# A change to a kernel

A Trainium2 kernel in raw Bass. Each change is traced through the code before it is run; then its result is given, and at the end why.

## The inputs

From the reference program:

~~~python
D_MODEL = 1024
BATCH = 1
SEQ = 128
DEPTH = 4
DEC_BATCH = 1
DEC_SEQ = 256
PAST_LEN = 128
GRID_W = 64
N_MIXERS = 3
N_HEADS = 16
N_KV_HEADS = 4
HEAD_DIM = 64
Q_PER_KV = N_HEADS // N_KV_HEADS
QKV_DIM = (N_HEADS + 2 * N_KV_HEADS) * HEAD_DIM
WINDOW = 128
BLOCK = 128
ROPE_THETA = 10000.0
MLA_HEADS = 16
MLA_Q_LORA = 384
MLA_KV_LORA = 256
MLA_NOPE = 64
MLA_ROPE = 32
MLA_V = 64
N_EXPERTS = 16
N_GROUPS = 4
EXPERTS_PER_GROUP = N_EXPERTS // N_GROUPS
TOP_K = 2
D_EXPERT = 256
EPS = 1e-6
N_LAYERS_A = (DEPTH + 2) // 3
N_LAYERS_B = (DEPTH + 1) // 3
N_LAYERS_C = DEPTH // 3
kernel_name = 'hybrid_dit_prefix_denoise_step'
~~~

The reference program's inputs, by name, type and shape:

~~~text
x_prompt: float32 [1, 128, 1024]
x_sample: float32 [1, 256, 1024]
cache_swa_k: float32 [1, 2, 128, 4, 64]
cache_swa_v: float32 [1, 2, 128, 4, 64]
cache_qkn_k: float32 [1, 1, 128, 4, 64]
cache_qkn_v: float32 [1, 1, 128, 4, 64]
cache_mla_ckv: float32 [1, 1, 128, 256]
cache_mla_kpe: float32 [1, 1, 128, 32]
c: float32 [1, 1024]
c_ctx: float32 [1024]
w_mod: float32 [4, 1024, 6144]
b_mod: float32 [4, 6144]
norm_mix: float32 [4, 1024]
norm_ffn: float32 [4, 1024]
swa_wqkv: float32 [2, 1024, 1536]
swa_wo: float32 [2, 1024, 1024]
swa_sink: float32 [2, 16]
qkn_wqkv: float32 [1, 1024, 1536]
qkn_wo: float32 [1, 1024, 1024]
qkn_qnorm: float32 [1, 64]
qkn_knorm: float32 [1, 64]
mla_wdq: float32 [1, 1024, 384]
mla_qnorm: float32 [1, 384]
mla_wuq: float32 [1, 384, 1536]
mla_wdkv: float32 [1, 1024, 288]
mla_kvnorm: float32 [1, 256]
mla_wukv: float32 [1, 256, 2048]
mla_wo: float32 [1, 1024, 1024]
w_router: float32 [1024, 16]
router_bias: float32 [16]
moe_w_gate: float32 [4, 16, 1024, 256]
moe_w_up: float32 [4, 16, 1024, 256]
moe_w_down: float32 [4, 16, 256, 1024]
final_norm: float32 [1024]
~~~

## The kernel

This version passes the check below. Parts that the changes do not touch are left out, as marked.

~~~python
from contextlib import ExitStack
import numpy as np
import concourse.bass as bass
from concourse import mybir
F32 = mybir.dt.float32
U32 = mybir.dt.uint32
BF16 = mybir.dt.bfloat16
ALU = mybir.AluOpType
ACT = mybir.ActivationFunctionType
AX = mybir.AxisListType
P = 128
D = 1024
KC = D // P
DEPTH = 4
# ... lines 15 to 18 left out
NT = NB * P
H, G, DH = 16, 4, 64
E, DE = 16, 256
UC = 256
R = 8
TILE = 32
FIXED = 4
WIDE, NARROW = 3 * TILE, 2 * TILE
LARGE = 4
SIZES = [NARROW] * FIXED + [WIDE] * LARGE + [NARROW] * (E - FIXED - LARGE)
STARTS = [sum(SIZES[:i]) for i in range(E)]
SLOTS = sum(SIZES)
BLOCKS = SLOTS // P
LATE = 2
STORED = BLOCKS - LATE
FURTHER = NT - NARROW
PASSES = -(-FURTHER // P)
STEPS = PASSES * E
SLOT_ROWS = SLOTS + E * FURTHER
VC = 704
QKV_ORDER = (4, 0, 1, 2, 3, 5)
ROPED = (5, 10, 12, 17)
GATE_UP = ((0, 1), (2, 3), (8, 9), (10, 11))
DOWN = (4, 5, 6, 7, 12)
BIG = 1e6
NONE = 1024.0
SLOT_COUNT = 15
MLA_Q, MLA_KV, ROPE, DQK = 384, 256, 32, 96
EPS = 1e-6
NEG = -2.0 ** 100
def host_constants():
    tokens = np.arange(256)
    row, col = (tokens // 64).astype(np.float32), (tokens % 64).astype(np.float32)
    def rope(d):
        quarter = d // 4
        inv = np.float32(10000.0) ** (-np.arange(quarter, dtype=np.float32) / np.float32(quarter))
        ang = np.concatenate([row[:, None] * inv, col[:, None] * inv], axis=-1).astype(np.float32)
        both = np.stack([np.cos(ang), np.sin(ang)], axis=1).astype(np.float32)
        return both.reshape(2, P, d).transpose(1, 0, 2)
    r, c = np.arange(P)[:, None], np.arange(P)[None, :]
    masks = np.stack([np.where(c <= r, 0.0, NEG), np.where(c >= r, 0.0, NEG)], axis=1)
    first = np.tile(np.concatenate([np.arange(16, 0, -1), np.arange(4, 0, -1)])[None], (P, 1))
    out = dict(ident=np.eye(P), masks=masks.reshape(P, 2 * P), rope64=rope(64).reshape(P, 128),
               rope32=rope(32).reshape(P, 64), first=first,
               before=r < c, slot_no=np.tile(np.arange(LATE * P)[None], (P, 1)), quarters=r % 32 == np.arange(E)[None],
               ebase=np.tile(np.array(STARTS)[None], (P, 1)), ecap=np.tile(np.array(SIZES)[None], (P, 1)),
               erest=np.tile(FURTHER * np.arange(E)[None], (P, 1)),
               beyond=np.concatenate([r + P * np.arange(PASSES)[None],
                                      np.where(r + P * np.arange(PASSES)[None] < FURTHER,
                                               r + P * np.arange(PASSES)[None], BIG)], axis=1))
    return {k: np.ascontiguousarray(v, dtype=np.float32) for k, v in out.items()}
def mixer_units(L):
    if KINDS[L] < 2:
        return [("qkv", u) for u in QKV_ORDER] + [("wo", u) for u in range(4)]
# ... lines 73 to 90 stand in the diff
    return QKV_ORDER if KINDS[L] < 2 else range(4)
def opening(L):
    steps = []
    for b in range(NB):
        steps += [("norm", b)] + [("unit", u) for u in projections(L)[2 * b:2 * b + 2]]
    return steps
def opened_units(L):
    return mixer_units(L)[:len(projections(L))]
def tile_place(n):
    return max(i for i in range(E) if STARTS[i] <= n * TILE)
def block_places(blk):
    return [tile_place(4 * blk + t) for t in range(4)]
def first_block(i):
    return STARTS[i] // P
def last_block(i):
    return (STARTS[i] + SIZES[i] - 1) // P
def ends_in(blk):
    return [i for i in range(E) if last_block(i) == blk]
PROJ_LANES = {"dq": (3.5, 1.8), "dkv": (3.5, 0.7)}
ATT_SPAN = (56.0, 45.0, 101.0, 56.0)
LOAD_SPAN, LOAD_SPAN_MOE, AHEAD = 2.45, 2.9, 16
def unit_times():
    begin, end, mark = {}, {}, {}
    def run(key, now, span):
        begin[key], end[key] = now, now + span
        return now + span
    def run_mods(units, now):
        for key in units:
            now = run(key, now, 0.95)
        return now
    run_mods([("mod", 0, v, q) for v in range(2) for q in range(4)], 25.0)
    now = 38.0
    for L in range(DEPTH):
        mods, opened = mod_units(L), opened_units(L)
        now = run_mods(mods["first"], now + 3.0)
        for i, (name, u) in enumerate(opened):
            now += 3.0 if i in (2, 4) else 0.0
            begin[name, L, u] = now
            now += PROJ_LANES[name][u] if name in PROJ_LANES else 3.45
        for name, u in opened:
            now += 2 * PROJ_LANES[name][u] if name in PROJ_LANES else 6.9
            end[name, L, u] = now
            now = run_mods(mods.get((name, u), []), now)
        if KINDS[L] == 2:
            now += 12.0
            for name, u in mixer_units(L)[len(opened):-4]:
                now = run_mods(mods[name, u], run((name, L, u), now, 7.5))
            for u in range(2):
                end["ukv", L, u] = now + ATT_SPAN[L] * (1 + 2 * u) / 4 + 6.0
        else:
            now += 9.0
        mark["turned", L] = now
        mark["heads", L] = now = now + ATT_SPAN[L]
        for u in range(4):
            begin["wo", L, u], end["wo", L, u] = now + 1.0 + 3.6 * u, now + 33.6 + 3.6 * u
        mark["mixed_in", L] = now + 45.0
        at = run_mods(mods["route"][:4], now + 52.0)
        run_mods(mods["route"][4:], at + 3.0)
        mark["held", L] = now + 68.0
        now += 75.0
        for e in range(E):
            for part in ("moe_g", "moe_u"):
                begin[part, L, e], end[part, L, e] = now + 12.05 * first_block(e), now + 12.05 * last_block(e) + 7.4
            begin["moe_d", L, e] = now + 12.05 * first_block(e) + 18.3
            end["moe_d", L, e] = now + 12.05 * last_block(e) + 22.8
        now += 12.05 * BLOCKS + 19.0
        mark["summed", L] = now
    return begin, end, mark
def phase_of(key):
# ... lines 160 to 165 stand in the diff
    if name in ("moe_g", "moe_u"):
        pairs = ((0, 1), (2, 3), (8, 9), (10, 11)) + (((4, 5),) if key[2] >= FIXED else ())
        return [pair if name == "moe_g" else pair[1:] for pair in pairs]
    if name == "moe_d":
        late = (13,) if last_block(key[2]) < BLOCKS - 3 else tuple(range(6)) + (8, 9, 10, 11) if key[2] >= E - FIXED else ()
        return [(slot,) for slot in (6, 7, 12) + late]
    if name == "wo":
        return [(slot,) for slot in (4, 5, 6, 7)]
    if phase == "route":
        return [(2,), (3,), (12,)] if key[2] == 0 and key[3] < 3 else [(slot,) for slot in (4, 5, 6, 7, 13)]
    if name == "ukv":
        return [(slot,) for slot in (0, 1, 2, 3)]
    if name == "mod" and key[2] < 2:
        return [(slot,) for slot in range(R)]
    return [(slot,) for slot in tuple(range(R)) + ((9, 13, 14) if KINDS[L] < 2 else (13, 14))]
def home_opens(slot, phase, mark):
    L, part = phase
    if part == "moe":
        late = {13: "mixed_in", 8: "heads", 9: "heads", 12: "heads"}
        if slot in (10, 11):
            return mark["turned" if KINDS[L] < 2 else "heads", L]
        return mark[late[slot], L] if slot in late else 0.0
    if part == "route":
        return mark["mixed_in", L] if slot == 13 else mark["heads", L] if slot == 12 else 0.0
    return mark["summed", L - 1] if part == "main" and slot in (9, 13, 14) and L > 0 else 0.0
def plan_ring():
    begin, end, mark = unit_times()
    waiting = sorted(begin, key=lambda key: (begin[key], end[key]))
    place, order, fills, free_at, now = {}, [], [0] * SLOT_COUNT, [0.0] * SLOT_COUNT, 0.0
    def opens(key):
        name, phase = key[0], phase_of(key)
        if name[:3] == "moe" and key[2] >= FIXED:
            return mark["held", phase[0]]
        return 0.0
    def choice(key):
        if key[0] == "moe_u":
            return None
        phase = phase_of(key)
        free = {home: max(max(free_at[s], home_opens(s, phase, mark)) for s in home) for home in homes(key)}
        best = min(free, key=free.get)
        at = max(free[best], opens(key))
        safe = [k for k in waiting if k != key and not (key[0] == "moe_g" and k == ("moe_u",) + key[1:])]
        return (at, best) if not safe or at <= min(begin[k] for k in safe) else None
    def take(key, slot):
        place[key] = (slot, fills[slot])
        fills[slot] += 1
        free_at[slot] = end[key]
        order.append(key)
        waiting.remove(key)
    while waiting:
        found = []
        for n, key in enumerate(waiting[:AHEAD]):
            c = choice(key)
            if c:
                found.append((max(c[0], now), n, key, c[1]))
        at, _, key, home = min(found)
# ... lines 222 to 227 left out
def plan_jobs():
    order = [("cond", "v"), ("gains", "v")]
    alt = "va"
    for L in range(DEPTH):
        part = "qkv" if KINDS[L] < 2 else "lat"
        for n, (what, at) in enumerate(opening(L)):
# ... lines 234 to 264 left out
    for n, (key, eng) in enumerate(order):
# ... lines 266 to 269 left out
def build(nc, A):
# ... lines 271 to 273 left out
    with ctx:
# ... lines 275 to 315 left out
        before = sb("before", [P, P])
# ... lines 317 to 347 left out
        over_f = sb("over_f", [1, 2 * DEPTH + 3])
        over = ctx.enter_context(nc.sbuf_tensor("over", [1, 2 * DEPTH + 3], U32))
        ov_f = sb("ov_f", [P, 4])
        ov_idx = ctx.enter_context(nc.sbuf_tensor("ov_idx", [P, 2], U32))
        m_all = nc.dram_tensor("m_all", [DEPTH * 6, 4, 32, UC], F32).ap()
# ... lines 353 to 356 left out
        qkv = work[:, 0:NB * 1536].rearrange("p (b n) -> p b n", b=NB)
# ... lines 358 to 365 left out
        late = [xn[:, k, 0:NB * LATE * P].rearrange("p (b n) -> p b n", b=NB) for k in range(2)]
# ... lines 367 to 404 left out
        mod_stored, mod_copied, mod_cols_in = [sem("mod_stored0"), sem("mod_stored1")], sem("mod_copied"), sem("mod_cols_in")
# ... lines 406 to 461 left out
        def phases_to(L, part):
            parts = ("main", "route", "moe")
            return [(l, q) for l in range(L + 1) for q in parts if l < L or parts.index(q) <= parts.index(part)]
        def mod_at(L, v):
            return 6 * L + v
# ... lines 467 to 470 left out
        def wait_mod_stored(eng, L, v):
            n = mod_at(L, v) + 1
# ... lines 473 to 478 left out
        def last_reader_of(key):
            if key[0] in ("qkv", "wo", "uq") and key[3] == 2:
# ... lines 481 to 489 left out
        CHUNKS = {L: ([range(H)] if KINDS[L] < 2 else [range(4 * c, 4 * c + 4) for c in range(4)])
                  for L in range(DEPTH)}
# ... lines 492 to 505 left out
        def dest(key):
            ps = job_bank(key)
            if key[0] == "qkv":
                _, L, u, b = key
                if u < 4:
                    return qkv[:, b, u * UC:(u + 1) * UC], ps[:, 0:UC]
                if u == 4:
                    return (qkv[:, b, 1024:1536].rearrange("p (g t d) -> p g t d", g=G, t=2),
# ... lines 514 to 522 left out
            if key[0] == "uq":
                _, L, u, b = key
                return qkv[:, b, u * 512:(u + 1) * 512], ps[:, :]
# ... lines 526 to 538 left out
        def further_passes(eng, L, step, after=None, blocks=None, ahead=None):
            eng.wait_ge(over_ready, L + 1)
            flag = eng.value_load(over[0:1, L:L + 1], min_val=0, max_val=1)
            with eng.If(flag > 0):
                if blocks is not None:
                    eng.wait_ge(y_full, blocks)
                gone = eng.value_load(over[0:1, DEPTH + L:DEPTH + L + 1], min_val=0, max_val=STEPS * (DEPTH - 1))
# ... lines 546 to 557 left out
        def unit_heads(u):
            n = UC if u < 4 else 2 * UC
            return qkv[:, :, u * UC:u * UC + n], squares[:, 0:NB * n].rearrange("p (b n) -> p b n", b=NB)
# ... lines 561 to 565 left out
        def _(sp):
# ... lines 567 to 603 left out
            def fill_weight(key):
                name, L, u = key
                s = STACK[L]
                if name == "qkv":
# ... lines 608 to 640 left out
            def fill_next(key):
# ... lines 642 to 645 left out
                if key[0] == "mod":
# ... lines 647 to 652 left out
            for L in range(DEPTH):
                until = ring_order.index(last_expert[L]) + 1
                for key in ring_order[at:until]:
                    fill_next(key)
                    if key == ("mod", 0, 1, 3):
# ... lines 658 to 668 left out
        def _(pool):
# ... lines 670 to 685 left out
            def load_gate(L, g):
                v = (2, 5)[g]
                wait_mod_stored(pool, L, v)
                for c in range(2):
                    pool.dma_start(gbc[:, g, c, :].rearrange("p (t n) -> p t n", t=4),
                                   m_all[mod_at(L, v), :, c, :].partition_broadcast(P)).then_inc(gate_in[g], 16)
            def load_columns(L, s):
# ... lines 693 to 695 left out
                src = m_all[mod_at(L, 3 * s):mod_at(L, 3 * s) + 2, :, 0:2, :].rearrange(
# ... lines 697 to 701 left out
            link(nc.gpsimd.memset(ones[:, :], 1.0))
            pool.sem_inc(ys_free, 2)
            pool.sem_inc(ov_done, 1)
            last_slot, last_stored = pool.to_reg(SLOT_ROWS - 1), pool.to_reg(STORED * P - 1)
            last_token = pool.to_reg(NT - 1)
            link(nc.gpsimd.memset(no_id[:, :], 0))
            nc.gpsimd.memset(ov_id[:, :], 0)
            pool.dma_start(ids.rearrange("(p n) o -> p (n o)", p=P), no_id[:, :]).then_inc(ids_zeroed, 16)
            last_beyond = pool.to_reg(E * FURTHER - 1)
            def rows_at(ap):
                return bass.IndirectOffsetOnAxis(ap=ap, axis=0)
            def norm_power(n, b):
                pool.wait_ge(sumsq, 3 * n + b + 1)
                rms_power(small[:, b:b + 1], small[:, 4 + b:5 + b], D, rstd_ready)
            nsq = 0
            for L in range(DEPTH):
                s, kind = STACK[L], KINDS[L]
                for b in range(NB):
                    norm_power(2 * L, b)
                if L > 0:
                    pool.wait_ge(x_moe_v, 3 * L)
                if KINDS[L] < 2:
                    ck, cv = (("cache_swa_k", "cache_swa_v"), ("cache_qkn_k", "cache_qkn_v"))[KINDS[L]]
                    for dup in range(2):
                        pool.dma_start(kc[:, :, dup, :], A[ck][0, s]).then_inc(cache_in, 16)
                    pool.dma_start(Vg[:, 3, :], A[cv][0, s].rearrange("t g d -> t (g d)")).then_inc(cache_in, 16)
                if KINDS[L] == 1:
                    for i, u in enumerate(QKV_ORDER[:5]):
                        n = NB * (4 if u < 4 else 8)
                        pool.wait_ge(head_ms, i + 1)
                        rms_power(small[:, 8:8 + n], small[:, 32:32 + n], DH, head_rstd)
                    pool.wait_ge(qk_ready, 1)
                if KINDS[L] == 2:
                    pool.dma_start(ckv[:, 3, 0:256], A["cache_mla_ckv"][0, s]).then_inc(cache_in, 16)
                    link(nc.gpsimd.memset(kpe[:, :, :], 0.0))
                    pool.dma_start(kpe[:, 3, 64:96], A["cache_mla_kpe"][0, s]).then_inc(cache_in, 16)
                    pool.wait_ge(lat_sq, 1)
                    rms_power(small[:, 8:14], small[:, 14:20], 1, lat_rstd)
                if kind < 2:
                    sk, sv = (("state_swa_k", "state_swa_v"), ("state_qkn_k", "state_qkn_v"))[kind]
                    wait_evacuated(pool, ("qkv", L, 4, 0), ("qkv", L, 5, 0))
                    pool.dma_start(A[sk][0, s], qkv[:, 0, 1024:1536].rearrange("p (g t d) -> p g t d", g=G, t=2)
                                   [:, :, 0, :]).then_inc(states, 16)
                    pool.dma_start(A[sv][0, s].rearrange("t g d -> t (g d)"), Vg[:, 0, :]).then_inc(states, 16)
                else:
                    pool.wait_ge(roped_v, ROPED[L] - 1)
                    pool.dma_start(A["state_mla_ckv"][0, s], ckv[:, 0, 0:256]).then_inc(states, 16)
                    pool.dma_start(A["state_mla_kpe"][0, s], kpe[:, 0, 64:96]).then_inc(states, 16)
                if L == 0:
                    wait_evacuated(pool, *[("qkv", L, u, b) for u in range(6) for b in range(NB)])
                    link(nc.gpsimd.memset(xg[:, 0, :], 0.0))
                    for blk in range(STORED):
                        pool.dma_start(y_slots[blk * P:(blk + 1) * P, :], xg[:, 0, :]).then_inc(y_zeroed, 16)
                pool.wait_ge(slot_used[13], released(13, *phases_to(L, "main")))
# ... lines 756 to 762 stand in the diff
                        pool.wait_ge(wo_mul, g + 1)
                        xs = x[:, b, u * UC:(u + 1) * UC]
                        nc.gpsimd.tensor_tensor(xs, xs, wo_tmp[:, g % 4, :], ALU.add).then_inc(x_mixed, 1)
                    norm_power(2 * L + 1, b)
                pool.wait_ge(x_mixed, 12 * L + 12)
                pool.wait_ge(states, 32 * (L + 1))
# ... lines 769 to 774 stand in the diff
                def block_in(blk):
                    if blk > 2:
                        pool.wait_ge(xT_full, BLOCKS * L + blk - 1)
                    nc.gpsimd.indirect_dma_start(xg[:, blk % 2, :], None, h_rows, rows_at(id_of[:, blk:blk + 1]),
                                                 bounds_check=last_token, oob_is_err=False).then_inc(g_in[blk % 2], 16)
                def stored_at(blk):
                    return 16 * ((STORED + 1 - blk % 2) // 2 * L + blk // 2 + 1)
                def block_out(blk):
                    pool.wait_ge(y_lo, BLOCKS * L + blk + 2)
                    pool.wait_ge(y_hi, BLOCKS * L + blk + 2)
                    pool.wait_ge(outs_ready, 2 * L + 1 + (blk > 2))
                    nc.gpsimd.indirect_dma_start(y_slots, rows_at(out_of[:, blk:blk + 1]), ys[:, blk % 2, :], None,
                                                 bounds_check=last_stored, oob_is_err=False).then_inc(y_out[blk % 2], 16)
                def stored(blk):
                    pool.wait_ge(y_out[blk % 2], stored_at(blk))
                    pool.sem_inc(ys_free, 1)
                if L == 0:
                    pool.wait_ge(y_zeroed, 16 * STORED)
                block_in(1)
                block_in(2)
                pool.sem_inc(near_issued, 1)
                if L > 0:
                    pool.wait_ge(comb_full, 6 * L)
                    pool.sem_inc(ys_free, LATE)
                for blk in range(STORED):
                    if blk in (0, 4):
                        pool.wait_ge(far_ids, 2 * L + 1 + blk // 4)
                    if blk + 3 < BLOCKS:
                        block_in(blk + 3)
                    block_out(blk)
                    if blk > 0:
                        stored(blk - 1)
                    if blk == 2 and L < DEPTH - 1:
                        load_columns(L + 1, 0)
                stored(STORED - 1)
                pool.wait_ge(late_turned, 2 * (L + 1))
                pool.wait_ge(slot_used[13], released(13, *phases_to(L, "moe")))
                for b in range(NB):
                    if b == 2:
                        pool.wait_ge(y_hi, BLOCKS * (L + 1) + 1)
                    for k, (dst, landed) in enumerate(((y_first, first_in), (y_second, second_in))):
                        nc.gpsimd.indirect_dma_start(dst[b], None, y_slots, rows_at(row_of[:, k, b:b + 1]),
                                                     bounds_check=last_stored, oob_is_err=False).then_inc(landed[b], 16)
                def ids_by_slot(gone):
                    pool.wait_ge(ids_zeroed, 16)
                    pool.sem_inc(ov_issued, 1)
                    for b in range(NB):
                        for k in range(2):
                            nc.gpsimd.indirect_dma_start(ids, rows_at(row_of[:, k, b:b + 1]), own_id[:, b:b + 1],
                                                         None, bounds_check=last_slot,
                                                         oob_is_err=False).then_inc(ids_out, 16)
                    pool.wait_ge(ids_out, pool.snap(gone * 2 + 96))
                    pool.sem_inc(ov_issued, 1)
                def step(n, q, e):
                    pool.wait_ge(ov_idx_ready, n + 1)
# ... lines 830 to 850 left out
            pool.wait_ge(x_moe_v, 3 * DEPTH - 2)
            pool.dma_start(gbc[:, 0, 0, :], A["final_norm"].partition_broadcast(P)).then_inc(x_in, 16)
            for b in range(NB):
                norm_power(2 * DEPTH, b)
            for b in range(NB):
                pool.wait_ge(xn_ready, 3 * 2 * DEPTH + b + 1)
# ... lines 857 to 859 left out
            pool.wait_ge(states, 32 * DEPTH)
        @block.scalar
        def _(act):
# ... lines 863 to 894 left out
            def mods_out(units):
                for key in mods_done(units):
                    at = mod_at(key[1], key[2])
# ... lines 898 to 901 left out
                    nc.scalar.copy(m_out[:, at % 2, :], mod_bank(key[2])[:, 0:UC]).then_inc(mod_copied, 1)
                    act.wait_ge(mod_copied, at + 1)
# ... lines 904 to 926 left out
            mods_out([("mod", 0, 0, 3), ("mod", 0, 1, 3)])
            for L in range(DEPTH):
                kind, s, mods = KINDS[L], STACK[L], mod_units(L)
                part = "qkv" if kind < 2 else "lat"
# ... lines 931 to 942 left out
                if kind < 2:
                    for i, u in enumerate(QKV_ORDER):
                        evacuate(*[("qkv", L, u, b) for b in (1, 2)])
                        if kind == 1 and u < 5:
                            wait_evacuated(act, *[("qkv", L, u, b) for b in range(NB)])
# ... lines 948 to 951 left out
                        mods_out(mods["qkv", u])
# ... lines 953 to 1043 left out
                mods_out(mods["route"])
# ... lines 1045 to 1074 left out
            for b in range(NB):
                norm_in(2 * DEPTH, b)
        @block.vector
        def _(dve):
# ... lines 1079 to 1149 left out
            def route(L):
# ... lines 1151 to 1257 left out
            def far_rows(L, i):
                if i == 2:
                    dve.wait_ge(far_full, 3 * L + 1)
                of_slot = late[i % 2]
# ... lines 1262 to 1292 left out
            def late_rows(L):
# ... lines 1294 to 1297 left out
                for b in range(NB):
                    for k in range(2):
                        last = V_.tensor_scalar(late[k][:, b, :], slot_no[:, :], row_late[:, k, b:b + 1],
                                                wk[:, k, b:b + 1], ALU.is_equal, ALU.mult)
                link(last)
                V_.tensor_tensor(late[0], late[0], late[1], ALU.add).then_inc(late_ready, 1)
# ... lines 1304 to 1314 left out
            def overflow(L):
# ... lines 1316 to 1320 left out
                top = over_f[0:1, 2 * DEPTH + 2:2 * DEPTH + 3]
                link(V_.tensor_reduce(top, load[0:1, :], AX.X, ALU.max))
                link(V_.tensor_scalar(over_f[0:1, L:L + 1], top, 0.5, None, ALU.is_gt))
                link(V_.scalar_tensor_tensor(out=over_f[0:1, DEPTH + L + 1:DEPTH + L + 2], in0=over_f[0:1, L:L + 1],
                                             scalar=float(STEPS), in1=over_f[0:1, DEPTH + L:DEPTH + L + 1],
                                             op0=ALU.mult, op1=ALU.add))
                V_.tensor_copy(over[:, :], over_f[:, :]).then_inc(over_ready, 1)
            for L in range(DEPTH):
                kind = KINDS[L]
                part = "qkv" if kind < 2 else "lat"
# ... lines 1331 to 1357 left out
                if kind < 2:
# ... lines 1359 to 1373 left out
                    def turn_heads(i, u):
                        if kind == 1:
                            dve.wait_ge(qk_ready, i + 1)
                        else:
                            wait_evacuated(dve, *[("qkv", L, u, b) for b in (1, 2)])
# ... lines 1379 to 1383 left out
                    for i, u in enumerate(QKV_ORDER):
                        if u < 5:
                            evacuate(*[("qkv", L, u, b) for b in (1, 2)])
                        if i > 0:
                            if kind == 1:
                                normalise(i - 1, QKV_ORDER[i - 1])
                            turn_heads(i - 1, QKV_ORDER[i - 1])
                        if kind == 1 and u < 5:
                            sum_squares(i, u)
                        if u == 5:
                            evacuate(*[("qkv", L, u, b) for b in (1, 2)])
                else:
# ... lines 1396 to 1420 left out
                    rope(dve, V_, qkv[:, 1:3, :].rearrange("p b (h d) -> p b h d", d=DQK)[:, :, :, 64:96],
# ... lines 1422 to 1505 left out
                picks = route(L)
# ... lines 1507 to 1532 left out
                for blk in range(BLOCKS):
# ... lines 1534 to 1556 left out
                    if blk == 6 and L < DEPTH - 1:
                        mod_columns(L + 1, 0)
                if L == DEPTH - 1:
                    add_rows(L, 0, 0)
                gated_out(BLOCKS - 1)
                if L < DEPTH - 1:
# ... lines 1563 to 1633 left out
            def final(b):
                dve.wait_ge(rstd_ready, 3 * 2 * DEPTH + b + 1)
                V_.scalar_tensor_tensor(out=xn[:, b, :], in0=x[:, b, :], scalar=small[:, 4 + b:5 + b],
                                        in1=gbc[:, 0, 0, :], op0=ALU.mult, op1=ALU.mult).then_inc(xn_ready, 1)
            add_rows(DEPTH - 1, 2, 0)
            add_rows(DEPTH - 1, 2, 1)
            dve.wait_ge(x_in, 32)
            final(0)
            add_late(DEPTH - 1, 2)
# ... lines 1643 to 1645 left out
        def _(pe):
# ... lines 1647 to 1653 left out
            def mod_unit(key):
                _, L, v, q = key
                at = mod_at(L, v)
                out = mod_bank(v)
                if q == 0:
                    if v >= 4:
                        pe.wait_ge(mod_copied, at - 1)
# ... lines 1661 to 1703 left out
            mods([("mod", 0, 0, q) for q in range(4)])
            norm_turn(0, 0)
            mods([("mod", 0, 1, q) for q in range(4)])
            for L in range(DEPTH):
                kind = KINDS[L]
                if L == 0:
                    for v in range(2):
                        pe.wait_ge(mod_copied, v + 1)
# ... lines 1712 to 1716 left out
                for what, at in opening(L):
# ... lines 1718 to 1723 left out
                    elif kind < 2:
                        wait_unit(("qkv", L, at))
                        project(("qkv", L, at, 0), ("qkv", L, at), hT, KC, UC)
# ... lines 1727 to 1731 left out
                if kind < 2:
                    for u in QKV_ORDER:
                        for b in (1, 2):
                            project(("qkv", L, u, b), ("qkv", L, u), hT, KC, UC)
                        mods(mod_of["qkv", u])
# ... lines 1737 to 1759 left out
                    for b in range(4):
                        ins = pe.transpose(job_bank(key)[0:DQK, b * P:(b + 1) * P], kpe[:, b, :], ident[:, :])
                    done(ins)
                    wait_evacuated(pe, *[("qlT", L, c) for c in range(3)], *[("ckvT", L, c) for c in range(2)],
                                   ("kpeT", L))
                    for u in range(3):
                        wait_unit(("uq", L, u))
                        for b in range(NB):
                            project(("uq", L, u, b), ("uq", L, u), qlT, 3, 512)
                        mods(mod_of["uq", u])
                    for u in range(2):
                        wait_unit(("ukv", L, u))
                        w = unit(("ukv", L, u)).rearrange("p (c h n) -> p c h n", c=2, h=8)
                        for kb in range(4):
                            key = ("V", L, u, kb)
                            wait_bank_free(pe, key)
                            for c in range(2):
                                ins = mm(job_bank(key)[:, :].rearrange("p (h d) -> p h d", h=8),
                                         ckvT[:, c, kb * P:(kb + 1) * P], w[:, c, :, 64:128], c == 0, c == 1)
                            done(ins)
                        mods(mod_of["ukv", u])
                def scores(j, half):
                    if kind < 2:
                        at = [(slice(0, 64), j, j // 2), (slice(64, 128), j, j // 2)]
                    else:
                        at = [(slice(0, DQK), (2 * j + odd) % 8, (2 * j + odd) % 4) for odd in range(2)]
                    keys = [("S", L, j, half, odd) for odd in range(2)]
                    for key in keys:
                        wait_bank_free(pe, key)
                    b = 1 + half
                    for key, (r, q, kk) in zip(keys, at):
                        ins = mm(job_bank(key)[:, 0:384], qT[r, q, b * P:(b + 1) * P], kT[r, kk, P:4 * P],
                                 True, kind != 0)
                        if half == 1 and kind != 0:
                            done(ins)
                    for key in keys if kind == 0 else ():
                        ins = mm(job_bank(key)[:, P * (1 - half):P * (2 - half)], ident_h[:, :], masks_h[:, half, :],
                                 False, True)
                        if half == 1:
                            done(ins)
                    for key, (r, q, kk) in zip(keys, at) if half == 0 else ():
                        done(mm(job_bank(key)[:, 384:512], qT[r, q, 0:P], kT[r, kk, 0:P], True, True))
                def turn(j, half, odd):
                    n = L * 8 + j
                    pe.wait_ge(probs, 4 * n + 2 * half + odd + 1)
                    if 2 * n + half > 0:
                        pe.wait_ge((pt_v, pt_a)[odd], 2 * n + half)
                    for t in range((4, 3)[half]):
                        ins = pe.transpose(bank[4 + odd][:, t * P:(t + 1) * P],
                                           pp[:, 0, odd, 512 * half + t * P:512 * half + (t + 1) * P], ident[:, :])
                    ins.then_inc(pt_full, 1)
                def weigh(j):
                    n = L * 8 + j
                    pe.wait_ge(pt_v, 2 * n + 2)
                    pe.wait_ge(pt_a, 2 * n + 2)
# ... lines 1815 to 1821 stand in the diff
                            vc = (j // 2 if kind < 2 else 2 * j + odd) * DH
                            values = (Vg if kind < 2 else V)[:, kb, vc:vc + DH]
                            ins = mm(bank[6][odd * DH:(odd + 1) * DH, c0:c0 + w], values,
                                     pp[:, 1, odd, off:off + w], kb < 2, kb in (0, 3))
                    ins.then_inc(o_full, 1)
                def spread_rden(j):
                    n = L * 8 + j
                    pe.wait_ge(rden_ready, n + 1)
# ... lines 1830 to 1836 stand in the diff
                                     rden[:, 2 * j + odd, b:b + 1].to_broadcast([P, DH]), ident[:, :], True, True)
                    ins.then_inc(r_full, 1)
                if L > 0:
                    pe.wait_ge(x_moe_v, 3 * L)
                if kind < 2:
                    if kind == 1:
                        pe.wait_ge(qk_ready, 5)
                    pe.wait_ge(roped_v, ROPED[L])
                    pe.wait_ge(cache_in, 16 * (3, 6, 0, 11)[L])
                    wait_evacuated(pe, *[("qkv", L, u, b) for u in range(6) for b in range(NB)])
                    for p in range(8):
                        key = ("qT", L, p)
                        wait_bank_free(pe, key)
                        for b in range(NB):
                            ins = pe.transpose(job_bank(key)[:, b * P:(b + 1) * P], qkv[:, b, p * P:(p + 1) * P],
                                               ident[:, :])
                        done(ins)
                    for g in range(G):
                        key = ("kT", L, g)
                        wait_bank_free(pe, key)
                        for b in range(4):
                            src = (qkv[:, b, 1024 + g * P:1024 + (g + 1) * P] if b < 3 else
                                   kc[:, g, :, :].rearrange("p t d -> p (t d)"))
                            ins = pe.transpose(job_bank(key)[:, b * P:(b + 1) * P], src, ident[:, :])
                        done(ins)
                for heads in CHUNKS[L]:
                    if kind == 2:
                        for h in heads:
                            key = ("kT", L, h)
                            wait_bank_free(pe, key)
                            w = unit(("ukv", L, h // 8)).rearrange("p (c h n) -> p c h n", c=2, h=8)
                            for c in range(2):
                                ins = mm(job_bank(key)[0:64, :], w[:, c, h % 8, 0:64], ckvT[:, c, :], c == 0, c == 1)
                            done(ins)
                        if heads[0] == 0:
                            pe.wait_ge(roped_v, ROPED[L])
                            wait_evacuated(pe, *[("uq", L, 2, b) for b in range(NB)],
                                           *[("V", L, 1, kb) for kb in range(4)])
                        for h in heads:
                            key = ("qT", L, h)
                            wait_bank_free(pe, key)
                            for b in range(NB):
                                ins = pe.transpose(job_bank(key)[0:DQK, b * P:(b + 1) * P],
                                                   qkv[:, b, h * DQK:(h + 1) * DQK], ident[:, :])
                            done(ins)
                        wait_evacuated(pe, *[(w, L, h) for h in heads for w in ("qT", "kT")])
                    else:
                        wait_evacuated(pe, *[("qT", L, p) for p in range(8)], *[("kT", L, g) for g in range(G)])
                    pairs = range(heads[0] // 2, heads[-1] // 2 + 1)
                    if L == 0:
                        pe.wait_ge(const_in, 16 * 18)
                        pe.wait_ge(masks_ready, 1)
                    scores(pairs[0], 0)
                    scores(pairs[0], 1)
# ... lines 1891 to 1942 left out
                mods(mod_of["route"][:4])
# ... lines 1944 to 1955 left out
                mods(mod_of["route"][4:])
# ... lines 1957 to 1969 left out
                def turn_gated(src):
                    for c in range(2):
                        ins = pe.transpose(bank[2][:, c * P:(c + 1) * P], src[:, c::2], ident[:, :])
                    return ins
                def down(a_t, w):
                    for half in range(2):
                        for c in range(2):
                            ins = mm(bank[4 + half][:, :], a_t[:, c, :], w[:, c, half * 512:(half + 1) * 512],
                                     c == 0, c == 1)
                    return ins
                def both(e):
                    g, u = ring_place[("moe_g", L, e)][0], ring_place[("moe_u", L, e)][0]
                    assert u == g + 1
                    return slots(g, 2).rearrange("p s (k n) -> p s k n", k=KC)
                def block_gate_up(blk):
                    n, slot = BLOCKS * L + blk, blk % 2
                    of = block_places(blk)
                    for e in sorted(set(of)):
                        wait_unit(("moe_g", L, e))
                        wait_unit(("moe_u", L, e))
                    pe.wait_ge(xT_a, n + 2)
                    pe.wait_ge(xT_v, n + 2)
                    pe.wait_ge(act_full, n + 1)
                    for k in range(KC):
                        for t in range(4):
                            at = slice(t * TILE, (t + 1) * TILE)
                            ins = mm(bank[slot][at, :].rearrange("p (s n) -> p s n", s=2), xT[:, slot, k, at],
                                     both(of[t])[:, :, k, :], k == 0, k == KC - 1)
                    ins.then_inc(au_full, 1)
                def block_down(blk):
                    n, slot = BLOCKS * L + blk, blk % 2
                    of = block_places(blk)
                    for e in sorted(set(of)):
                        wait_unit(("moe_d", L, e))
                    pe.wait_ge(acT_ready, n + 2)
                    pe.wait_ge(y_lo, n + 1)
                    pe.wait_ge(y_hi, n + 1)
                    if blk == 0:
                        pe.wait_ge(mod_copied, min(6 * L + 8, 24))
                    for half in range(2):
                        for c in range(2):
                            for t in range(4):
                                at = slice(t * TILE, (t + 1) * TILE)
                                w = unit(("moe_d", L, of[t])).rearrange("p (k n) -> p k n", k=2)
                                ins = mm(bank[4 + half][at, :], actT[:, slot, c, at],
                                         w[:, c, half * 512:(half + 1) * 512], c == 0, c == 1)
                    ins.then_inc(y_full, 1)
                def loaded(blk):
                    return 16 * (BLOCKS // 2 * L + blk // 2 + 1 if blk % 2 else (BLOCKS - 1) // 2 * L + blk // 2)
                def gather_rows(n):
                    pe.wait_ge(first_ready, L + 1)
                    pe.wait_ge(xT_a, n + 1)
                    pe.wait_ge(xT_v, n + 1)
                    wait_evacuated(pe, *[("hrow", L, b, half) for b in range(NB) for half in range(2)])
# ... lines 2024 to 2029 stand in the diff
                    ins.then_inc(xT_full, 1)
                def turn_late(i):
                    if i == 0:
                        pe.wait_ge(late_ready, L + 1)
                        pe.wait_ge(ids_ready, L + 1)
                        pe.wait_ge(far_ids, 2 * L + 2)
                        n = max(n for n in range(jobs["rank", L][0] + 1) if n % 4 == 3)
                        pe.wait_ge(freed[job_at[n][1]], job_at[n][2])
                    pe.wait_ge(lateT_ready, 2 * L + i // 4)
                    for m in range(i, min(i + 4, NB * LATE)):
                        b, at = m // LATE, m % LATE * P
                        ins = pe.transpose(bank[3][:, (m - i) * P:(m - i + 1) * P], late[0][:, b, at:at + P], ident[:, :])
                    ins.then_inc(late_turned, 1)
                def turn_columns():
                    pe.wait_ge(mod_cols_in, 16 * (2 * (L + 1)))
                    pe.wait_ge(lateT_ready, 2 * (L + 1))
                    pe.transpose(bank[3][:, 256:288], m_in[:, 0, :], ident[0:32, 0:32]).then_inc(cols_turned, 1)
                def add_late(b):
                    if b == 0:
                        pe.wait_ge(lateT_ready, 2 * (L + 1))
                        pe.wait_ge(cols_ready, min(L + 1, DEPTH - 1))
                        pe.wait_ge(act_full, BLOCKS * (L + 1) + 2)
                        pe.wait_ge(acT_ready, BLOCKS * (L + 1) + 1)
                    for half in range(2):
                        for j in range(LATE):
                            n = BLOCKS * (L + 1) - LATE + j
                            pe.wait_ge(y_lo, n + 2)
                            pe.wait_ge(y_hi, n + 2)
                            ins = mm(bank[COMB[b][half]][:, :], lateT[:, b * LATE + j, :],
                                     ys[:, (STORED + j) % 2, half * 512:(half + 1) * 512], j == 0, j == LATE - 1)
                        ins.then_inc(comb_full, 1)
                def slot_ids():
                    pe.wait_ge(near_ready, L + 1)
                    n = max(n for n in range(jobs["rank", L][0] + 1) if n % 4 == 3)
                    pe.wait_ge(freed[job_at[n][1]], job_at[n][2])
                    for blk in range(3):
                        for b in range(NB):
                            at = first_of[:, b, :] if blk == 0 else near[:, b, (blk - 1) * P:blk * P]
                            ins = mm(bank[3][:, blk:blk + 1], at, id_less[:, b:b + 1], b == 0, b == NB - 1)
                    ins.then_inc(ids_full, 1)
                def far_products(i):
                    pe.wait_ge(far_ready, 3 * L + i + 1)
                    for at in range(2):
                        blk = 3 + 2 * i + at
                        for b in range(NB):
                            ins = mm(bank[3][:, blk:blk + 1], late[i % 2][:, b, at * P:(at + 1) * P], id_less[:, b:b + 1],
                                     b == 0, b == NB - 1)
                    ins.then_inc(far_full, 1)
                gather_rows(BLOCKS * L)
                for blk in range(BLOCKS):
                    n, slot = BLOCKS * L + blk, blk % 2
                    block_gate_up(blk)
                    if blk == 0:
                        far_products(0)
# ... lines 2084 to 2094 left out
                    if blk == 6 and L < DEPTH - 1:
# ... lines 2096 to 2142 left out
~~~

## The check

Each version is built for the chip and then run in the instruction-level simulator with its race detector on. The run must end, and the outputs must be finite and agree with the reference within bounds. A version can fail by a data race, a semaphore race, a deadlock, NaN or inf, wrong values, a read of memory that it has not written, or a refusal by the build. The simulator fills memory that was never written with NaN and refuses most reads of bytes that still belong to an earlier tile. The race detector takes semaphore waits and drains, with what follows from them, as order. Queue order serves between TensorE's matmuls and transposes, except in the row-tile case below; on another engine it does not order a compute instruction's write after an earlier compute instruction's read, whatever the distance. It also counts as data races, when nothing orders them, two engines on one PSUM bank and 32-partition quadrant, reads included; two matmuls from different row tiles of one tiling mode into one bank and quadrant; and two Pool instructions in which different Q7 cores both read or both write the same 16 partitions, the cores being counted from each operand's start partition. A wait on an engine's compute instruction covers its earlier compute instructions. Most reads of SBUF or PSUM bytes last written under another tensor's name are refused, padding included.

## Change 1, to the kernel above

~~~diff
--- before.py
+++ after.py
@@ -73,18 +73,20 @@
     return ([("dq", 0), ("dq", 1), ("dkv", 0), ("dkv", 1)] + [("uq", u) for u in range(3)]
             + [("ukv", u) for u in range(2)] + [("wo", u) for u in range(4)])
 def mod_units(L):
-    late = [("mod", L, v, q) for v in range(2, 6) for q in range(4)]
-    early = [("mod", L + 1, v, q) for v in range(2) for q in range(4)] if L < DEPTH - 1 else []
+    late = [("mod", L, v, q) for v in range(2, 6 if L < DEPTH - 1 else 5) for q in range(4)]
+    early = [("mod", *((L + 1, v) if L < DEPTH - 1 else (L, 5)), q) for v in range(2 if L < DEPTH - 1 else 1)
+             for q in range(4)]
     first = 0 if L == 0 else 2
     if KINDS[L] < 2:
-        counts = [(("qkv", u), n) for u, n in zip(QKV_ORDER, (2, 2, 3, 3, 3, 3) if L == 0 else (3, 3, 2, 2, 2, 2))]
+        per_unit = (2, 2, 3, 3, 3, 3) if L == 0 else (3, 3, 2, 2, 2, 2) if L < DEPTH - 1 else (2, 2, 2, 2, 1, 1)
+        counts = [(("qkv", u), n) for u, n in zip(QKV_ORDER, per_unit)]
     else:
         counts = [(("dkv", 1), 4), (("uq", 0), 2), (("uq", 1), 2), (("uq", 2), 2), (("ukv", 0), 2), (("ukv", 1), 2)]
     units, at = {"first": late[:first]}, first
     for key, n in counts:
         units[key] = late[at:at + n]
         at += n
-    assert at == 16
+    assert at == len(late)
     units["route"] = early
     return units
 def projections(L):
@@ -160,6 +162,8 @@
     name, L = key[0], key[1]
     if name[:3] == "moe":
         return L, "moe"
+    if name == "mod" and L == DEPTH - 1 and key[2] == 5:
+        return L, "route"
     return (L - 1, "route") if name == "mod" and key[2] < 2 and L > 0 else (L, "main")
 def homes(key):
     name, (L, phase) = key[0], phase_of(key)
@@ -756,7 +760,8 @@
                 load_gate(L, 0)
                 load_columns(L, 1)
                 pool.wait_ge(slot_used[14], released(14, *phases_to(L, "main")))
-                load_gate(L, 1)
+                if L < DEPTH - 1:
+                    load_gate(L, 1)
                 for b in range(NB):
                     for u in range(4):
                         g = 12 * L + 4 * b + u
@@ -769,6 +774,8 @@
                 for b in range(NB):
                     wait_evacuated(pool, *[("hrow", L, b, half) for half in range(2)])
                     pool.dma_start(h_rows[b * P:(b + 1) * P, :], xn[:, b, :]).then_inc(h_out, 16)
+                if L == DEPTH - 1:
+                    load_gate(L, 1)
                 pool.wait_ge(rows_ready, L + 1)
                 pool.wait_ge(h_out, 48 * (L + 1))
                 pool.wait_ge(ids_ready, L + 1)
@@ -1815,7 +1822,7 @@
                     if n > 0:
                         pe.wait_ge(o_ready, n)
                     if j == 0:
-                        pe.wait_ge(mod_copied, 6 * L + 6)
+                        pe.wait_ge(mod_copied, 6 * L + (6 if L < DEPTH - 1 else 5))
                     for kb, c0, w in ((0, 0, P), (1, P, 2 * P), (2, P, 2 * P), (3, P, 2 * P)):
                         off = (3 if kb == 0 else kb - 1) * 2 * P
                         for odd in range(2):
@@ -1830,7 +1837,7 @@
                     if n > 0:
                         pe.wait_ge(r_copied, n)
                     if j == 0:
-                        pe.wait_ge(mod_copied, 6 * L + 6)
+                        pe.wait_ge(mod_copied, 6 * L + (6 if L < DEPTH - 1 else 5))
                     for b in range(NB):
                         for odd in range(2):
                             ins = mm(bank[7][odd * DH:(odd + 1) * DH, b * P:(b + 1) * P],
@@ -2024,6 +2031,8 @@
                     for k in range(KC):
                         if k == KC // 2:
                             slot_ids()
+                            if L == DEPTH - 1:
+                                pe.wait_ge(mod_copied, mod_at(L, 5) + 1)
                         for b in range(NB):
                             ins = mm(bank[6 + k // 4][:, k % 4 * P:(k % 4 + 1) * P], xn[:, b, k * P:(k + 1) * P],
                                      first_of[:, b, :], b == 0, b == NB - 1)
~~~

### Trace

1. The hunks, in order.
 - `mod_units`: the last layer's `late` drops to v 2..4. `early` becomes `("mod", 3, 5, q)`, and a new count tuple is used.
 - `phase_of`: `("mod", 3, 5, q)` moves to phase `(3, "route")`. This touches ring slots.
 - Pool: `load_gate(3, 1)` moves from before the mixing loop to after the `h_rows` stores. It touches gbc half 1, `gate_in[1]` and `m_all`.
 - PE `weigh` and `spread_rden`: at L=3 the `mod_copied` threshold goes from 24 to 23. Banks 6 and 7 are touched.
 - PE `gather_rows`: at k=4 of L=3 a new wait `mod_copied >= 24` is added.

2. Counts. `ROPED` and the layer counts give two layers of the first kind, and the printed branches give L=2 as the latent layer, so L=3 has `KINDS < 2`.
 - L=3: `late` has 3·4 = 12 units, `first` is 2, and (2,2,2,2,1,1) sums to 10. The cursor ends at 12 = `len(late)`.
 - L=0: 0 + 2+2+3+3+3+3 = 16. L=1: 2 + 14 = 16. L=2: 2 + 4+2·5 = 16.
 - `assert at == len(late)` holds in all four.
 - The route list is 8 units for L<3 and 4 for L=3. The comprehension yields `("mod", 3, 5, 0..3)`. Every `mod` key still occurs once, and `mod_at(3,5)` = 23 is still last.

3. Does `mod_copied` still count in index order? The last layer makes v=2, 3, 4 in `first` plus the qkv units, reaching 23. Then v=5 in route makes it 24. `mods_out(mods["route"])` on ACT was empty at L=3 and now has one finished vector, so the 24th increment has an issuer. On PE, `mods(mod_of["route"][:4])` takes all four units and `[4:]` is empty, so none is lost.

4. Thresholds in attention. At L=3 the old wait for 24 in `weigh(0)` would never be met, because v=5 now comes later. It becomes `6 * L + 5` = 23, which means v=4 is copied. `if v >= 4: pe.wait_ge(mod_copied, at - 1)` shows v=4 reusing v=2's bank and v=5 reusing v=3's. So by 23 both banks of the pair are read out before `bank[6]` and `bank[7]` are written. `block_down(0)` waits `min(26, 24)` = 24, which is still reachable.

5. Which bank does v=5 use? `mod_bank` is left out. The attention waits guard banks 6 and 7, and two banks alternate over v 2..5. The new wait sits where k becomes 4, where `bank[6 + k // 4]` becomes bank 7. That fits v=5 on bank 7 and v=4 on bank 6. A reversed pair would expose k=0..3 of the gather to ACT's read; no printed line supports that reading.

6. Could v=5 meet an attention read of bank 7? The q=0 wait is for 22, which orders only the v=3 copy. The last `spread_rden` result is read and counted by `r_copied`, and its product feeds the output projection. The route mods stand in PE's stream after attention and the `wo` projections, which need the finished head outputs, so the bank-7 read should precede them. The exact waits are in left-out lines 1891 to 1942. The job waits use every fourth job (`n % 4 == 3`) for bank 3, which points to jobs on banks 0..3 and away from bank 7.

7. After v=5, bank 7 is next written by the gather. At k=4 PE waits for 24. The Trainium skill's PSUM page calls two engines on one bank and quadrant at once a collision, and this wait keeps the ACT copy apart from the gather's writes. For k<4 only bank 6 is written, last used by v=4 and by attention.

8. Can that wait deadlock? ACT must reach `mods_out(mods["route"])` without needing the second half of the gather. The call stands before the 30 left-out lines 1045 to 1074 at the end of the layer, where the MoE blocks and their `xT` evacuations most plausibly lie. `slot_ids()` runs before the wait, so DVE and Pool still get their ids. No printed cycle appears.

9. Ring placement. `homes` for v=5 in route falls to slots 4, 5, 6, 7, 13, because `key[2] == 0` is false. `home_opens` gives `mixed_in` for slot 13. In the timing model `wo` ends by now+44.4 and `mixed_in` is now+45, while the mods begin at now+52, so the planner has room. Slot 14 carries no route or MoE unit at all. `released(14, *phases_to(L, "main"))` counts by phase, so moving v=5 out of main stays consistent. Slot 13 still holds gate 0 until mixing ends. The runtime wait for that fill is in left-out lines 567 to 603, and earlier layers already send route units to slot 13. Whether it derives its layer from the phase or from the key cannot be read.

10. Pool's `load_gate`. Left in the old place, it would have waited for v=5 before mixing, which v=5 itself follows. The new place is after the `hrow` evacuations, and `wait_mod_stored(pool, 3, 5)` orders the read of `m_all` after its store. The slot-14 wait remains unconditional and earlier. Old readers of gbc half 1 are the previous layer's expert sums, covered by `pool.wait_ge(x_moe_v, 3 * L)`. `gate_in[1]` still receives two increments of 16 in this layer, so totals match.

11. Does Pool now hold others up? Behind it come `rows_ready` and the block gathers. ACT's copy and store of v=5 depend on PE's mods, not on those gathers. PE's route mods need weights from SP, whose slot-13 fill could need only `x_mixed`, already finished by Pool. No cycle closes.

12. Weighing. The counts, thresholds and moved gate load agree. The riskiest new access is the v=5 matmul and its ACT copy on bank 7 during routing, closed toward the gather by `pe.wait_ge(mod_copied, mod_at(L, 5) + 1)`. The forecast is a pass.

Verdict before the run: it passes the check (chance of passing: 77 in 100).

### Result

The version passed the check.

## Why change 1 passed

A near version deadlocked:

~~~text
DeadlockException: Deadlock detected!
simulate(): machine quiescent with 41 timeline(s) still parked — deadlock:
  core 0 I-1398: parked on SemWait { wait: SyncWait { sync_type: semaphore, id: 176, ant_name: Some("o_ready"), wait_mode: sem_ge_imm, wait_value: Some(32), wait_reg: None }, receive_overhead_ns: 0 }
  core 0 I-15146: parked on SemWait { wait: SyncWait { sync_type: semaphore, id: 150, ant_name: Some("mod_copied"), wait_mode: sem_ge_imm, wait_value: Some(24), wait_reg: None }, receive_overhead_ns: 29 }
[cut]
~~~

From that version to this one:

~~~diff
--- before.py
+++ after.py
@@ -1823,5 +1823,5 @@
                         pe.wait_ge(o_ready, n)
                     if j == 0:
-                        pe.wait_ge(mod_copied, 6 * L + 6)
+                        pe.wait_ge(mod_copied, 6 * L + (6 if L < DEPTH - 1 else 5))
                     for kb, c0, w in ((0, 0, P), (1, P, 2 * P), (2, P, 2 * P), (3, P, 2 * P)):
                         off = (3 if kb == 0 else kb - 1) * 2 * P
@@ -1838,5 +1838,5 @@
                         pe.wait_ge(r_copied, n)
                     if j == 0:
-                        pe.wait_ge(mod_copied, 6 * L + 6)
+                        pe.wait_ge(mod_copied, 6 * L + (6 if L < DEPTH - 1 else 5))
                     for b in range(NB):
                         for odd in range(2):
~~~

The easiest break is the order at L=3. Hunk 1 moves `("mod", 3, 5, q)` out of the qkv units into route, and PE issues `mods(mod_of["route"][:4])` after attention. `mod_at(3, 5)` is 23, so `mod_copied` reaches 24 only after that call. Before it the count stops at 23, when v=4 is copied.

Hunks 5 and 6 lower the `weigh(0)` and `spread_rden(0)` waits from 24 to `6 * L + 5` = 23, which v=2, 3 and 4 supply. PE then passes attention and issues v=5. Hunk 7 places the wait for 24 in `gather_rows`, after the producing call.

The near version differs only in hunks 5 and 6. There PE waits for 24 ahead of its own matmuls for the 24th copy. Its message shows I-15146 parked on `mod_copied` at 24; this is likely one of those two waits, since the message names neither line nor engine. Another timeline is parked on `o_ready` at 32, the total after eight pairs in each of four layers, which a stop at L=3 cannot reach.

The rule is from the code: a wait must not stand on PE's stream ahead of the work that meets it. Without hunks 5 and 6 a chip should hang too, since the count cannot reach 24; that was not run.

The trace in hindsight. Step 4 decided it: the old threshold of 24 at L=3 could not be met, because v=5 comes later on PE, and `6 * L + 5` = 23 is met by v=4's copy. The near run agrees.

Recounted: `late` is 12 = 2+10, route is 4 units, v=5's q=0 wait is 22, and `min(26, 24)` is 24.

Steps 4 and 5 infer the bank pairing, since `mod_bank` is left out. Steps 6, 8, 9 and 11 rest on left-out lines, and step 9's "already send route units to slot 13" is only permitted by `homes`, not shown. The pass settles for this schedule in the simulator that no deadlock or race arose there; it does not show which bank v=5 uses.

To carry over. When work that raises a counting semaphore moves later in one engine's program, recheck every wait on that semaphore standing before its new place on the same engine, and for any threshold that counted the moved increment, either lower it, if what the wait guards does not need that increment, or move the wait behind the work.
